# A change to a kernel

A Trainium2 kernel in Tile. Each change is traced through the code before it is run; then its result is given, and at the end why.

## The inputs

From the reference program:

~~~python
D_MODEL = 1024
BATCH = 1
SEQ = 1024
DEPTH = 1
N_META = 16
Q_BLOCK = 128
N_DIFF_HEADS = 4
DIFF_QK_DIM = 64
DIFF_V_DIM = 2 * DIFF_QK_DIM
DIFF_WIDTH = N_DIFF_HEADS * DIFF_V_DIM
N_SB_HEADS = 8
SB_HEAD_DIM = 64
SB_WIDTH = N_SB_HEADS * SB_HEAD_DIM
MIX_WIDTH = DIFF_WIDTH + SB_WIDTH
PROJ_SIZES = (
    N_DIFF_HEADS * 2 * DIFF_QK_DIM,
    N_DIFF_HEADS * 2 * DIFF_QK_DIM,
    N_DIFF_HEADS * DIFF_V_DIM,
    N_SB_HEADS * SB_HEAD_DIM,
    N_SB_HEADS * SB_HEAD_DIM,
    N_SB_HEADS * SB_HEAD_DIM,
)
PROJ_WIDTH = sum(PROJ_SIZES)
D_FF = 2816
CONV_WIDTH = 3
EPS = 1e-6
kernel_name = "hymba_diffattn_stickbreaking_convffn"
_drawn_inputs = setup_inputs
def setup_inputs(seed: int = 0) -> dict:
    key = jax.random.key(seed)
    ks = jax.random.split(key, 16)
    f32 = jnp.float32
    nrm = lambda k, shape, s: jax.random.normal(k, shape, f32) * s
    return {
        "x": nrm(ks[0], (BATCH, SEQ, D_MODEL), 1.0),
        "meta_tokens": nrm(ks[1], (N_META, D_MODEL), 1.0),
        "g_attn": 1.0 + nrm(ks[2], (DEPTH, D_MODEL), 0.02),
        "w_in": nrm(ks[3], (DEPTH, D_MODEL, PROJ_WIDTH), D_MODEL ** -0.5),
        "lam_q1": nrm(ks[4], (DEPTH, DIFF_QK_DIM), 0.1),
        "lam_k1": nrm(ks[5], (DEPTH, DIFF_QK_DIM), 0.1),
        "lam_q2": nrm(ks[6], (DEPTH, DIFF_QK_DIM), 0.1),
        "lam_k2": nrm(ks[7], (DEPTH, DIFF_QK_DIM), 0.1),
        "g_diff": 1.0 + nrm(ks[8], (DEPTH, DIFF_V_DIM), 0.02),
        "g_sb": 1.0 + nrm(ks[9], (DEPTH, SB_HEAD_DIM), 0.02),
        "w_out": nrm(ks[10], (DEPTH, MIX_WIDTH, D_MODEL), MIX_WIDTH ** -0.5),
        "g_ffn": 1.0 + nrm(ks[11], (DEPTH, D_MODEL), 0.02),
        "w_up": nrm(ks[12], (DEPTH, D_MODEL, 2 * D_FF), D_MODEL ** -0.5),
        "conv_w": nrm(ks[13], (DEPTH, CONV_WIDTH, 2 * D_FF), CONV_WIDTH ** -0.5),
        "conv_b": nrm(ks[14], (DEPTH, 2 * D_FF), 0.01),
        "w_down": nrm(ks[15], (DEPTH, D_FF, D_MODEL), D_FF ** -0.5),
        "g_final": 1.0 + nrm(jax.random.fold_in(key, 99), (D_MODEL,), 0.02),
    }
def setup_inputs(seed=0):
    import zlib
    import numpy as np
    out = dict(_drawn_inputs(seed))
    spreads = {}
    factors = {'lam_k1': 3.76,
     'lam_q2': 3.955,
     'g_diff': 5.873,
     'g_sb': 4.522,
     'g_ffn': 4.637,
     'conv_b': 8.0,
     'g_final': 2.858}
    for name, (base, spread) in spreads.items():
        noise = np.random.default_rng([zlib.crc32(name.encode()), seed]).standard_normal(out[name].shape)
        drawn = base * np.exp(spread * noise) if base else spread * noise
        out[name] = __import__('jax').numpy.asarray(drawn.astype(out[name].dtype))
    for name, factor in factors.items():
        out[name] = (out[name] * factor).astype(out[name].dtype)
    return out
~~~

## The kernel

This version passes the check below. Parts that the changes do not touch are left out, as marked.

~~~python
from contextlib import ExitStack
import concourse.bass as bass
import concourse.tile as tile
from concourse import mybir
from concourse._compat import with_exitstack
from concourse.masks import make_identity
F32 = mybir.dt.float32
F32R = mybir.dt.float32r
BF16 = mybir.dt.bfloat16
I32 = mybir.dt.int32
AF = mybir.ActivationFunctionType
ALU = mybir.AluOpType
PSUM = bass.MemoryType.PSUM
DRAM = bass.MemoryType.DRAM
P = 128
D = 1024
SEQ = 1024
META = 16
L = SEQ + META
KT = D // P
NT = SEQ // P
TOK0 = META - 2
NQ = L - TOK0
DFF = 2816
NF = DFF // P
N_DIFF = 4
UNITS = 2 * N_DIFF
LAM_INIT = 0.8 - 0.6
EPS = 1e-6
NEG = -1.0e32
MAGIC = 1597463007.0
HALF = SEQ // 2
SUB = HALF // 2
PLAIN = 3
N_ROWS = 4
N_PAIRS = (NF - N_ROWS) // 2
G_PAIRS = 3
ENTRIES = 12
STAGED = 8
EARLY = 7
B_EARLY = 0
TL = True
A_BUFS = 7
ORDER = ((3, 0), (2, 0), (3, 1), (2, 1), (1, 0), (0, 0), (1, 1), (0, 1))
LATE_TILES = (5, 6, 7, 8)
EARLY_TILES = (3, 4, 0, 1, 2)
OUT_A, OUT_B, OUT_C = range(0, 3), range(3, 6), range(6, 8)
COL = 0.4219
UNIT_D = 21014.0
UNIT_S = 28514.0
PROJ_NS = 32500.0
OUT_NS = 28000.0
AHEAD = 0.05
WINDOW = 6000.0
S_AHEAD = 2
N_LATE = 12
AHEAD_OUT = 2
LOAD_NS = 4000.0
BEHIND = 2
def f(ap):
    return ap.bitcast(F32)
def tok_span(t):
    return (0, META) if t == 0 else (META + P * (t - 1), P)
def q_span(t):
    return (0, 2) if t == 0 else (2 + P * (t - 1), P)
def even_chunks(n, most):
    k = -(-n // most)
    out, at = [], 0
    for i in range(k):
        w = -(-(n - at) // (k - i))
        w += w % 2
        w = min(w, n - at)
        out.append((at, w))
        at += w
    return out
@with_exitstack
def hybrid_block(ctx: ExitStack, tc: tile.TileContext, x, meta, g_attn, w_in, lq1, lk1, lq2, lk2,
                 g_diff, g_sb, w_out, g_ffn, w_up, conv_w, conv_b, w_down, g_final, out):
    nc = tc.nc
    const = ctx.enter_context(tc.tile_pool(name="const", bufs=1))
    banks = ctx.enter_context(ExitStack())
    psum = banks.enter_context(tc.tile_pool(name="psum", bufs=2, space=PSUM))
    dram = ctx.enter_context(tc.tile_pool(name="dram", bufs=1, space=DRAM))
    def bank(tag):
        return psum.tile([P, 512], F32, tag=tag, name=f"ps_{tag}", bufs=2)
    nc.scalar.preload_act_table_set("natural_log_exp_and_others")
    ident = const.tile([P, P], F32, name="ident")
    make_identity(nc, ident)
    eps = const.tile([P, 1], F32, name="eps")
    nc.vector.memset(eps, EPS)
    one_d = const.tile([P, 1], F32, name="one_d")
    nc.vector.memset(one_d, 1.0 / 128.0)
    one_s = const.tile([P, 2], F32, name="one_s")
# ... lines 94 to 96 left out
    gd = const.tile([P, 1], F32, name="gd")
    gs = const.tile([P, 1], F32, name="gs")
    lam2 = const.tile([P, 2], F32, name="lam2")
    lam = const.tile([P, 1], F32, name="lam")
    cw = const.tile([P, 2 * NF, 3], F32, name="cw")
    cb = const.tile([P, 2 * NF], F32, name="cb")
    def small_inputs():
        lams = pr.tile([P, 6, 64], F32, tag="s", name="lams", bufs=3)
        lam4, lamp = lams[:, 0:4], lams[:, 4:6]
        for i, v in enumerate((lq1, lk1, lq2, lk2)):
            nc.sync.dma_start(lam4[:, i, :], v.broadcast_to([P, 64]))
        nc.sync.dma_start(gd, g_diff)
        nc.sync.dma_start(gs[0:64], g_sb)
        nc.sync.dma_start(gs[64:128], g_sb)
        nc.sync.dma_start(cw, conv_w)
        nc.sync.dma_start(cb, conv_b)
        nc.vector.tensor_scalar(gd, gd, 1.0 - LAM_INIT, None, op0=ALU.mult)
        nc.vector.tensor_tensor(lamp, lam4[:, 0::2, :], lam4[:, 1::2, :], op=ALU.mult)
        nc.vector.tensor_reduce(lam2, lamp, axis=mybir.AxisListType.X, op=ALU.add)
        nc.scalar.activation(lam2, lam2, AF.Exp)
        nc.vector.tensor_tensor(lam, lam2[:, 0:1], lam2[:, 1:2], op=ALU.subtract)
        nc.vector.tensor_scalar(lam, lam, -1.0, -LAM_INIT, op0=ALU.mult, op1=ALU.add)
    def rstd(pool, ss, n, tag):
        w = pool.tile([P, 4], F32, tag=tag, name=tag, bufs=4)
        l, y, m, u = (w[:n, i : i + 1] for i in range(4))
        nc.scalar.activation(l, ss, AF.Ln, bias=eps[:n], scale=1.0 / D)
        nc.scalar.activation(y, l, AF.Exp, scale=-0.5)
        nc.vector.tensor_scalar(m, ss, 1.0 / D, EPS, op0=ALU.mult, op1=ALU.add)
        nc.vector.tensor_scalar(u, m, y, y, op0=ALU.mult, op1=ALU.mult)
        nc.vector.tensor_scalar(u, u, -0.5, 1.5, op0=ALU.mult, op1=ALU.add)
        nc.vector.tensor_scalar(m, u, y, None, op0=ALU.mult)
        return m
    def rsqrt_cols(pool, src, scale, n, cols, tag, eps=None):
        w = pool.tile([P, 3, cols], F32, tag=tag, name=tag, bufs=3)
        m, y, u = (w[:n, i, :] for i in range(3))
        if eps is None:
            nc.vector.tensor_scalar(m, src, scale, EPS, op0=ALU.mult, op1=ALU.add)
        else:
            nc.vector.tensor_tensor(m, src, eps, op=ALU.add)
        nc.vector.tensor_scalar(y.bitcast(I32), m.bitcast(I32), 1, None, op0=ALU.logical_shift_right)
        nc.vector.tensor_scalar(y.bitcast(I32), y.bitcast(I32), -1.0, MAGIC, op0=ALU.mult, op1=ALU.add)
        for _ in range(3):
# ... lines 139 to 142 left out
    def transpose_half(src, n, places, tag):
        ps = bank(tag)
        v = ps.rearrange("p (a b) -> p a b", b=P)
        for j in range(4):
            nc.tensor.transpose(v[:, j, :n], src[:n, j * P : (j + 1) * P], ident[:n, :n])
        for hi, lo, c0, r0 in places:
            w = n - r0
            nc.scalar.copy(hi[:, :, c0 : c0 + w], v[:, :, r0:n])
            nc.vector.tensor_tensor(lo[:, :, c0 : c0 + w], v[:, :, r0:n], f(hi)[:, :, c0 : c0 + w], op=ALU.subtract)
    def transpose_split(src, n, places, tags):
        for half in range(2):
            ks = slice(half * 4, half * 4 + 4)
            transpose_half(src[:, 512 * half : 512 * half + 512], n,
                           [(hi[:, ks], lo[:, ks], c0, r0) for hi, lo, c0, r0 in places], tags[half])
    merged = dram.tile([UNITS, P, 2, NQ], F32, name="merged")
    y_rows = dram.tile([NT + 1, P, D], F32, name="y_rows")
    gated = dram.tile([N_ROWS, P, SEQ], F32, name="gated")
    blocks = dram.tile([N_PAIRS, 7, P, HALF], F32, name="blocks")
    down_sums = dram.tile([N_PAIRS, 2, P, D], F32, name="down_sums")
    left, left_out, right, right_a, right_b = (ExitStack() for _ in range(5))
    pw = ctx.enter_context(tc.tile_pool(name="pw", bufs=1, side="left"))
    pl = left.enter_context(tc.tile_pool(name="pl", bufs=1, side="left"))
    pn = ctx.enter_context(tc.tile_pool(name="pn", bufs=1, side="right"))
    pr = right.enter_context(tc.tile_pool(name="pr", bufs=1, side="right"))
    pk_odd = right_a.enter_context(tc.tile_pool(name="pk_odd", bufs=1, side="right"))
    pk_even = right_b.enter_context(tc.tile_pool(name="pk_even", bufs=1, side="right"))
    xT_hi = pl.tile([P, KT, L], F32R, name="xT_hi")
    xT_lo = pl.tile([P, KT, L], F32R, name="xT_lo")
    gains = []
    rows = {}
    def spread_gains():
        row = pr.tile([1, D], F32, tag="aT", name="g_attn_row", bufs=3)
        nc.sync.dma_start(row, g_attn)
        one = pr.tile([1, P], F32, tag="vT", name="one_row", bufs=2)
        nc.vector.memset(one, 1.0)
        for h in range(2):
            ps = bank("tr")
            nc.tensor.matmul(ps, one, row[:, 512 * h : 512 * h + 512], start=True, stop=True)
            gains.append(ps)
    def load_rows(ts_):
        for t in ts_:
            tag, bufs = ("a", A_BUFS) if t < A_BUFS else ("s", 3)
            rows[t] = pr.tile([P, D], F32, tag=tag, name="xt", bufs=bufs)
            nc.sync.dma_start(rows[t][: tok_span(t)[1]], meta if t == 0 else x[P * (t - 1) : P * t, :])
    def first_norm(t):
        t0, n = tok_span(t)
        xt = rows[t]
        ss = pr.tile([P, 1], F32, tag="ss", name="ss", bufs=4)
        junk = pn.tile([P, D], BF16, tag="yb", name="junk")
        nc.scalar.activation(junk[:n], xt[:n], AF.Square, accum_out=ss[:n])
        r = rstd(pr, ss[:n], n, "rs")
        for h, tag in enumerate(("s", "av")):
            hs, ks = slice(512 * h, 512 * h + 512), slice(4 * h, 4 * h + 4)
            nc.vector.scalar_tensor_tensor(xt[:n, hs], xt[:n, hs], r, gains[h][:n], op0=ALU.mult, op1=ALU.mult)
            transpose_half(xt[:, hs], n, [(xT_hi[:, ks], xT_lo[:, ks], t0, 0)], tag)
    table = pr.tile([P, L], F32, name="table")
    def fill_table():
        iota = pr.tile([P, L], I32, tag="s", name="iota", bufs=3)
        nc.gpsimd.iota(iota, pattern=[[1, L]], base=-(L - P), channel_multiplier=-1)
        nc.vector.tensor_copy(table, iota)
        nc.gpsimd.affine_select(table, table, pattern=[[-1, L]], compare_op=ALU.is_ge, fill=NEG, base=L - P, channel_multiplier=1)
    def w_in_tiles():
        for u in range(UNITS):
            i0 = u if u < N_DIFF else 3 * N_DIFF + (u - N_DIFF)
            for i in (i0 + N_DIFF, i0, i0 + 2 * N_DIFF):
                yield w_in[i]
        for u in range(AHEAD_OUT):
            yield w_out[P * u : P * (u + 1), :]
    raw_turn = [0]
    def raw_tile():
        t = pw.tile([P, D], F32, tag=f"raw{raw_turn[0] % 2}", name="raw")
        if 2 * N_PAIRS in sums_at or not sums_at:
            raw_turn[0] += 1
        return t
    sums_at = []
    def down_blocks(src, p, h):
        return [src(p, r).rearrange("p (c x) -> p c x", c=2)[:, :, SUB * h : SUB * h + SUB] for r in range(2)]
    def down_sums_piece():
        if not sums_at:
            sums_at.append(0)
            sums_at.append(None)
        step, b = sums_at
        if step == 2 * N_PAIRS:
            return
        p, h = divmod(step, 2)
        if b is None:
            b = pw.tile([P, 4, SUB], F32, tag=f"raw{1 - raw_turn[0] % 2}", name="down_b")
            for r, s in enumerate(down_blocks(lambda p, r: w_down[P * (N_ROWS + 2 * p + r) : P * (N_ROWS + 2 * p + r + 1), :], p, h)):
                nc.sync.dma_start(b[:, 2 * r : 2 * r + 2], s)
            sums_at[1] = b
            return
        b11, b12, b21, b22 = (b[:, i] for i in range(4))
        nc.gpsimd.tensor_tensor(b11, b12, b11, op=ALU.subtract)
        nc.gpsimd.tensor_tensor(b12, b22, b12, op=ALU.subtract)
        nc.gpsimd.tensor_tensor(b22, b22, b11, op=ALU.subtract)
        nc.gpsimd.tensor_tensor(b21, b21, b22, op=ALU.subtract)
        for r, d in enumerate(down_blocks(lambda p, r: down_sums[p, r], p, h)):
            nc.sync.dma_start(d, b[:, 2 * r : 2 * r + 2])
        sums_at[:] = step + 1, None
    def load_w(src):
        raw = raw_tile()
        nc.sync.dma_start(raw, src)
        if len(w_taken) == 2:
            both = pk_odd.tile([P, 2, D], F32R, tag="k", name="w_v0")
            hi, lo = both[:, 0], both[:, 1]
        else:
            hi = pw.tile([P, D], F32R, tag="wh", name="wh", bufs=2)
            lo = pw.tile([P, D], F32R, tag="wl", name="wl", bufs=2)
        w_taken.append(1)
        nc.scalar.copy(hi, raw)
        nc.gpsimd.tensor_tensor(lo, raw, f(hi), op=ALU.subtract)
        return hi, lo
    w_src, w_ready, w_taken = w_in_tiles(), [], []
    def load_next_w():
        for src in w_src:
            w_ready.append(load_w(src))
            break
    def take_w():
        while len(w_ready) < 2 and len(w_taken) < 3 * UNITS + AHEAD_OUT:
            load_next_w()
        return w_ready.pop(0)
    def proj_pieces(ps, hi, lo, c0, w):
        for kt in range(KT):
            for i, (a, b) in enumerate(((hi, xT_hi), (hi, xT_lo), (lo, xT_hi))):
                nc.tensor.matmul(ps[:, :w], a[:, kt * P : (kt + 1) * P], b[:, kt, c0 : c0 + w],
                                 start=(kt == 0 and i == 0), stop=(kt == KT - 1 and i == 2))
            yield 3 * w * COL
    def evac_stack(ps, dst, c0, w, scale):
        cs = slice(c0, c0 + w)
        for r, s in ((slice(0, 64), 0), (slice(64, 128), 1)):
            nc.scalar.activation(dst[r, s, cs], ps[r, :w], AF.Copy, scale=scale)
        for r, s, q in ((slice(0, 64), 0, slice(64, 128)), (slice(64, 128), 1, slice(0, 64))):
            nc.vector.scalar_tensor_tensor(dst[q, s, cs], ps[r, :w], scale, f(dst)[r, s, cs], op0=ALU.mult, op1=ALU.subtract)
    def project_kq(what, hi_lo, dst, u, c0, w):
        ps = bank("mm")
        yield from proj_pieces(ps, *hi_lo, c0 + (0 if what == "k" else TOK0), w)
        if u:
            down_sums_piece()
        evac_stack(ps, dst, c0, w, 2.0 ** (2 * u - 1) if what == "k" and u < N_DIFF else 1.0)
    def project_v(hi_lo, g, u):
        c0 = tok_span(g[0])[0]
        w = tok_span(g[-1])[0] + tok_span(g[-1])[1] - c0
        vT = pr.tile([P, 400], F32, tag="vT", name="vT", bufs=2)
        ps = bank("mm")
        yield from proj_pieces(ps, *hi_lo, c0, w)
        if u:
            down_sums_piece()
        nc.scalar.copy(vT[:, :w], ps[:, :w])
        return g, c0, vT
    def put_meta_values(src, v, diff):
        if diff:
            v0 = v[:, 0, 0, :]
            nc.gpsimd.memset(f(v0)[:80], 0.0)
            nc.scalar.copy(v0[:META], src[:, 0])
            nc.vector.tensor_tensor(v0[64 : 64 + META], src[:, 0], f(v0)[:META], op=ALU.subtract)
        else:
            v0 = v[:, 0]
            nc.gpsimd.memset(f(v0)[:48], 0.0)
            s4 = v0[:META].rearrange("p h (e d) -> p h e d", d=64)
            nc.scalar.copy(s4[:, :, 0, :], src[:, 0])
            nc.vector.tensor_tensor(s4[:, :, 1, :], src[:, 0], f(s4)[:, :, 0, :], op=ALU.subtract)
        nc.gpsimd.tensor_copy(v0[32 : 32 + META], f(v0)[:META])
    def put_values(g, c0, vT, v, diff):
        for ts_ in (g,) if g[0] else ((0,), g[1:]):
            ps = bank("tr")
            pv = ps.rearrange("p (a b) -> p a b", b=P)
            n = tok_span(ts_[0])[1]
            for j, tt in enumerate(ts_):
                t0 = tok_span(tt)[0] - c0
                nc.tensor.transpose(pv[:n, j, :], vT[:, t0 : t0 + n], ident)
            m = len(ts_)
            kk = slice(ts_[0], ts_[0] + m)
            src = pv[:n, :m, :]
            if diff:
                d_hi, d_lo = v[:n, kk, 0, :], v[:n, kk, 1, :]
            else:
                s4 = v[:n, kk].rearrange("p k h (e d) -> p k h e d", d=64)
                d_hi, d_lo = s4[:, :, :, 0, :], s4[:, :, :, 1, :]
                src = src.rearrange("p k (h d) -> p k h d", d=64)
            if ts_ == (0,):
                put_meta_values(src, v, diff)
                continue
            nc.scalar.copy(d_hi, src)
            nc.vector.tensor_tensor(d_lo, src, f(d_hi), op=ALU.subtract)
    units = {}
    done = {"scored": 0, "weighed": 0, "jobs": 0}
    def first_unit():
        kz = pk_even.tile([P, 2, L], F32R, tag="k", name="kz")
        qz = pk_even.tile([P, 2, NQ], F32R, tag="q", name="qz")
        v = pk_even.tile([P, NT + 1, 2, P], F32R, tag="v", name="v")
        load_rows((0, 1))
        spread_gains()
        load_rows((2,))
        load_next_w()
        load_rows((3,))
        load_next_w()
        load_rows((4, 5, 6))
        copied = None
        for i, g in enumerate(((0, 1, 2), (3, 4, 5), (6, 7, 8))):
            for t in g:
                first_norm(t)
            if i == 0:
                wk, wq = w_ready
                w_ready.clear()
                load_next_w()
                load_rows((7, 8))
            k0 = tok_span(g[0])[0]
            w = tok_span(g[-1])[0] + P - k0
            yield from project_kq("k", wk, kz, 0, k0, w)
            q0 = max(0, k0 - TOK0)
            yield from project_kq("q", wq, qz, 0, q0, w - (k0 + TOK0 if i == 0 else 0))
            if i == 2:
                units[0] = {"k": kz, "q": qz}
            if i == 0:
                wv = w_ready.pop()
                small_inputs()
                fill_table()
            fresh = yield from project_v(wv, g, 0)
            if copied:
                put_values(*copied, v, True)
                yield 300.0
            copied = fresh
        put_values(*copied, v, True)
        units[0]["v"] = v
        yield 300.0
    def project(u):
        diff = u < N_DIFF
        pk = pk_odd if u % 2 else pk_even
        yield lambda: u < 2 or done["scored"] >= u - 1
        kz = pk.tile([P, 2, L], F32R, tag="k", name="kz")
        qz = pk.tile([P, 2, NQ], F32R, tag="q", name="qz")
        wk = take_w()
        wq = take_w()
        for c0, w in even_chunks(L, 512):
            yield from project_kq("k", wk, kz, u, c0, w)
        wv = take_w()
        for c0, w in even_chunks(NQ, 512):
            yield from project_kq("q", wq, qz, u, c0, w)
        units[u] = {"k": kz, "q": qz}
        yield lambda: u < 2 or done["weighed"] >= u - 1
        v = pk.tile([P, NT + 1, 2, P], F32R, tag="v", name="v")
        copied = None
        for g in ((0, 1, 2, 3), (4, 5, 6), (7, 8)):
            fresh = yield from project_v(wv, g, u)
            if copied:
                put_values(*copied, v, diff)
                yield 327.0
            copied = fresh
        put_values(*copied, v, diff)
        units[u]["v"] = v
        yield 218.0
    pe_last = [None]
    def score_bank(t, m, i, z):
        qz, qs, kz, cq = z
        c, n = q_span(t)
        c0, w = even_chunks(META + P * t, 512)[i]
        wide = 256 if t == 1 else w
        ps = bank("s")
        nc.tensor.matmul(ps[:n, :wide], qz[:, m, c : c + n], kz[:, m, c0 : c0 + wide], start=True, stop=False)
        pe_last[0] = nc.tensor.matmul(ps[:n, :wide], qs[:, m, c - cq : c - cq + n], kz[:, m, c0 : c0 + wide], start=False, stop=True)
        return ps, c0, w, 2 * wide * COL
    def a_tile():
        return pr.tile([P, L], F32, tag="a", name="a", bufs=A_BUFS)
    def s_tile():
        return pr.tile([P, L + 1], F32, tag="s", name="s", bufs=3)
    sums = {}
    def diff_tile(t, u, z, found):
        n = q_span(t)[1]
        keys = META + P * t
        tab0 = L - keys if t else L - P - TOK0
        es = [a_tile(), s_tile()]
        s0 = sums[u][:n, t : t + 1]
        st = pr.tile([P, 8], F32, tag="st", name="st", bufs=4)
        s1, ratio = st[:n, 6:7], st[:n, 7:8]
        for m in range(2):
            s = es[m]
            least = 3.0e38
            for i in range(len(even_chunks(keys, 512))):
                ps, c0, w, cost = score_bank(t, m, i, z)
                at = st[:n, 3 * m + i : 3 * m + i + 1]
                nc.vector.tensor_tensor_reduce(
                    s[:n, c0 : c0 + w], ps[:n, :w], table[:n, tab0 + c0 : tab0 + c0 + w],
                    scale=-(2.0 ** (-2 * (u + 1))), scalar=least, op0=ALU.add, op1=ALU.min, accum_out=at)
                least = at
# ... lines 427 to 432 left out
    def stick_tile(t, m, z, found):
# ... lines 434 to 445 left out
        for dst, fill in ((s, 1.0), (b, 0.0)):
            nc.gpsimd.affine_select(dst[:n, d0 : d0 + dn], dst[:n, d0 : d0 + dn], pattern=[[-1, dn]], compare_op=ALU.is_gt,
                                    fill=fill, base=off, channel_multiplier=1)
        nc.gpsimd.memset(s[:n, keys : keys + 1], 1.0)
        rev = slice(keys - 1, None, -1)
        nc.vector.tensor_tensor_scan(s[:n, rev], s[:n, rev], s[:n, rev], 1.0, op0=ALU.mult, op1=ALU.bypass)
        (nc.gpsimd if t else nc.vector).tensor_tensor(b[:n, :keys], b[:n, :keys], s[:n, 1 : keys + 1], op=ALU.mult)
        found.append((t, b))
    jobs = []
    for u in range(UNITS):
        todo = [(c, m) for c, m in ORDER if m == 0 or u >= N_DIFF]
        for c, m in todo:
            ts_ = [2 * c + 1, 2 * c + 2] if c else [0, 1, 2]
            jobs.append({"u": u, "c": c, "m": m, "ts": ts_, "cq": q_span(ts_[0])[0], "w": sum(q_span(t)[1] for t in ts_),
                         "tiles": [], "scored": False, "last": (c, m) == todo[-1]})
    def score_strand():
        swapped = {}
        for job in jobs:
            u, cq, w = job["u"], job["cq"], job["w"]
            kz, qz = units[u]["k"], units[u]["q"]
            if u < N_DIFF and u not in sums:
                sums[u] = pr.tile([P, NT + 1], F32, tag="sums", name="sums", bufs=2)
                nc.gpsimd.memset(sums[u], 1.0)
            if (u, cq) not in swapped:
                qs = pr.tile([P, 2, 258], F32R, tag="qs", name="qs", bufs=3)
                nc.sync.dma_start(f(qs)[0:64, :, :w], f(qz)[64:128, :, cq : cq + w])
                nc.sync.dma_start(f(qs)[64:128, :, :w], f(qz)[0:64, :, cq : cq + w])
                swapped[u, cq] = qs
            z = (qz, swapped[u, cq], kz, cq)
            for t in job["ts"]:
                if u < N_DIFF:
                    yield from diff_tile(t, u, z, job["tiles"])
                else:
                    yield from stick_tile(t, job["m"], z, job["tiles"])
            job["scored"] = True
            if job["last"]:
                done["scored"] = u + 1
            yield 0.0
    pending = []
    def rounds_of(job):
        last = job["tiles"][-1][0]
        if job["tiles"][0][0] == 0:
            return [(0,), (1,), (2,)]
        return [(k, k + 1) for k in range(1, last - 1, 2)] + [(last, last - 1), (0,)]
    def turn(job, ks):
        tiles, cq, w, diff = job["tiles"], job["cq"], job["w"], job["u"] < N_DIFF
        ps = bank("tr")
        aT = pr.tile([P, 2, 512], F32R, tag="aT", name="aT", bufs=3)
        first = []
        for j, kt in enumerate(ks):
            kk0, kn = tok_span(kt)
            for t, a in tiles:
                if kt <= t:
                    qq, qn = q_span(t)
                    at = j * w + qq - cq
                    first.append(at)
                    pe_last[0] = nc.tensor.transpose(ps[:kn, at : at + qn], a[:qn, kk0 : kk0 + kn], ident[:qn, :qn])
        f0, end = min(first), w * len(ks)
        if ks == (0,):
            nc.gpsimd.memset(f(aT)[: job["meta"], 0, :w], 0.0)
            nc.scalar.copy(aT[:META, 0, :w], ps[:META, :w])
            nc.vector.tensor_tensor(aT[32 : 32 + META, 0, :w], ps[:META, :w], f(aT)[:META, 0, :w], op=ALU.subtract)
            if diff:
                nc.gpsimd.tensor_copy(aT[64 : 64 + META, 0, :w], f(aT)[:META, 0, :w])
        else:
            if f0:
                nc.gpsimd.memset(f(aT)[:kn, :, :f0], 0.0)
            nc.scalar.copy(aT[:kn, 0, f0:end], ps[:kn, f0:end])
            nc.vector.tensor_tensor(aT[:kn, 1, f0:end], ps[:kn, f0:end], f(aT)[:kn, 0, f0:end], op=ALU.subtract)
        pending.append((job, ks, aT))
        return 109.0 * len(first)
    def multiply():
        job, ks, aT = pending.pop(0)
        w, head, diff = job["w"], job["m"], job["u"] < N_DIFF
        if "av" not in job:
            job["av"] = bank("av")
        av, v = job["av"], units[job["u"]]["v"]
        cost = 0.0
        for part in range(2):
            for j, kt in enumerate(ks):
                kn = tok_span(kt)[1] if kt else job["meta"]
                for vi, ai in job["todo"] if kt else ((0 if diff else head, 0),):
                    if ai == part:
                        pe_last[0] = nc.tensor.matmul(av[:, :w], v[:kn, kt, vi, :], aT[:kn, ai, j * w : (j + 1) * w],
                                                      start=job["count"] == 0, stop=job["count"] == job["products"] - 1)
                        job["count"] += 1
                        cost += w * COL
        if job["count"] == job["products"]:
            weighed(job)
        return cost
    norms = []
    outs = {}
    def weighed(job):
        u, c, m, w, av = job["u"], job["c"], job["m"], job["w"], job["av"]
        if m == 0:
            o = pn.tile([P, 342], F32, tag="o", name="o", bufs=4)[:, :w]
            outs[c] = (job["cq"], w, o, job["ts"])
        o = outs[c][2]
        if u < N_DIFF:
            nc.scalar.copy(o, av[:, :w])
        else:
            tmp = pn.tile([64, 258], F32, tag="sq", name="tmp", bufs=2)
            nc.scalar.copy(tmp[:, :w], av[64:128, :w])
            nc.vector.tensor_tensor(o[64 * m : 64 * m + 64], av[0:64, :w], tmp[:, :w], op=ALU.add)
        if (u < N_DIFF or m == 1) and c % 2 == 0:
            norms.append((u, [outs.pop(c + 1), outs.pop(c)]))
        if job["last"]:
            done["weighed"] = u + 1
        done["jobs"] += 1
    def weigh_strand():
        for job in jobs:
            while pending and not job["scored"]:
                yield multiply()
            diff, head = job["u"] < N_DIFF, job["m"]
            job["todo"] = ((0, 0), (1, 0), (0, 1)) if diff else ((head, 0), (head, 1))
            job["meta"] = 64 + META if diff else 32 + META
            job["products"] = job["tiles"][-1][0] * len(job["todo"]) + 1
            job["count"] = 0
# ... lines 564 to 570 left out
    def norm_strand():
        for _ in range(2 * UNITS):
            u, chunks = norms.pop(0)
            diff = u < N_DIFF
            heads = 1 if diff else 2
            g = gd if diff else gs
            t0 = min(min(ts_) for *_, ts_ in chunks)
            cols = {t: slice(heads * (t - t0), heads * (t - t0 + 1)) for *_, ts_ in chunks for t in ts_}
            ms = bank("av")
            for cq, w, o, ts_ in chunks:
                sq = pn.tile([P, 258], F32, tag="sq", name="sq", bufs=2)
                nc.scalar.activation(sq[:, :w], o, AF.Square)
                for t in ts_:
                    at = q_span(t)[0] - cq
                    nc.tensor.matmul(ms[:, cols[t]], sq[:, at : at + P], one_d if diff else one_s, start=True, stop=True)
            n = heads * len(cols)
            if diff:
                s0 = sums[u][:, t0 : t0 + n]
                ep = pn.tile([P, 5], F32, tag="ep", name="ep", bufs=2)[:, :n]
                nc.vector.scalar_tensor_tensor(ep, s0, EPS, s0, op0=ALU.mult, op1=ALU.mult)
                y = rsqrt_cols(pn, ms[:, :n], None, P, n, "hn", ep)
            else:
                y = rsqrt_cols(pn, ms[:, :n], 1.0, P, n, "hn")
            yb = pn.tile([P, 10, 64], F32, tag="yb", name="yb")
# ... lines 595 to 598 left out
            for cq, w, o, ts_ in chunks:
# ... lines 600 to 605 left out
                mc = pn.tile([P, 2, 258], F32R, tag="mc", name="mc", bufs=2)
                nc.scalar.copy(mc[:, 0, :w], o)
                nc.gpsimd.tensor_tensor(mc[:, 1, :w], o, f(mc)[:, 0, :w], op=ALU.subtract)
                nc.sync.dma_start(merged[u, :, :, cq : cq + w], f(mc)[:, :, :w])
                for t in ts_:
# ... lines 611 to 613 left out
    def load_raw(src):
        raw = raw_tile()
        nc.sync.dma_start(raw, src)
        return raw
    def load_split(src, tag, raw=None):
        raw = load_raw(src) if raw is None else raw
        bufs = {"wu": (3, 3), "wd": (2, 1)}.get(tag, (2, 2))
        hi = room[tag].tile([P, D], F32R, tag=tag + "h", name=tag + "h", bufs=bufs[0])
        lo = room[tag].tile([P, D], F32R, tag=tag + "l", name=tag + "l", bufs=bufs[1])
        nc.scalar.copy(hi, raw)
        nc.gpsimd.tensor_tensor(lo, raw, f(hi), op=ALU.subtract)
        return hi, lo
    def load_out(us, tag):
        return [load_split(w_out[P * u : P * (u + 1), :], tag) for u in us]
    def resid(t):
        return room["accm"][:2] if t == 0 else room["acc"][:, t - 1, :]
    def load_merged(t, us):
        c, n = q_span(t)
        mt = room["wd"].tile([P, 3, 2, P], F32R, tag="mt", name="mt", bufs=3)
        if t == 0:
            nc.gpsimd.memset(f(mt)[:, : len(us), 0, :34], 0.0)
        for s in range(2):
            dst = f(mt)[:, : len(us), s, :n] if t else f(mt)[:, : len(us), 0, 32 * s : 32 * s + n]
            nc.sync.dma_start(dst, merged[us[0] : us[-1] + 1, :, s, c : c + n].rearrange("u p c -> p u c"))
        if us[0] == 0:
            nc.sync.dma_start(resid(t), x[P * (t - 1) : P * t, :] if t else meta[TOK0:META, :])
        return mt
    def out_meta(us, wo, mt):
        for h in range(2):
# ... lines 643 to 649 left out
            if us is OUT_C:
                low = pn.tile([P, 2, 258], F32, tag="mc", name="low", bufs=2).rearrange("p a b -> p (a b)")[:2, :512]
                nc.scalar.copy(low, room["accm"][32:34, hs])
                nc.vector.tensor_tensor(resid(0)[:, hs], resid(0)[:, hs], low, op=ALU.add)
        if us is OUT_C:
            square_sum(0)
    def square_sum(t):
        n = q_span(t)[1]
        junk = pn.tile([P, D], BF16, tag="yb", name="junk")
        nc.scalar.activation(junk[:n], resid(t), AF.Square, accum_out=room["ss"][:n, t : t + 1])
    def out_tile(t, us, wo, mt):
        n = q_span(t)[1]
        for h in range(2):
# ... lines 663 to 669 left out
            nc.vector.tensor_tensor(resid(t)[:, hs], resid(t)[:, hs], ps[:n], op=ALU.add)
        if us is OUT_C:
            square_sum(t)
    visits = [(us, t) for us, ts_ in ((OUT_A, LATE_TILES + EARLY_TILES), (OUT_B, LATE_TILES), (OUT_C, LATE_TILES),
                                      (OUT_B, EARLY_TILES), (OUT_C, EARLY_TILES)) for t in ts_]
    fetched = []
    def there(k):
        us, t = visits[k]
        return all((u, t) in merged_at for u in us)
    def fetch_until(k):
        while len(fetched) <= min(k, len(visits) - 1) and there(len(fetched)):
            us, t = visits[len(fetched)]
            fetched.append(load_merged(t, us))
    visit = [0]
    def out_part(us, wo, ts_):
        for t in ts_:
            k = visit[0]
            visit[0] += 1
            assert visits[k] == (us, t)
            if k >= len(fetched):
                yield lambda: there(k)
                fetch_until(k)
                yield LOAD_NS
            fetch_until(k + 2)
            yield from out_tile(t, us, wo, fetched[k]) if t else out_meta(us, wo, fetched[k])
    def out_strand():
        while len(w_ready) < AHEAD_OUT:
            load_next_w()
        raw = load_raw(w_out[P * AHEAD_OUT : P * (AHEAD_OUT + 1), :])
        left.close()
        pacc = ctx.enter_context(tc.tile_pool(name="pacc", bufs=1, side="left", reuse_waits="tile"))
        room["acc"] = pacc.tile([P, NT, D], F32, name="acc")
        room["w"] = pw
        room["wd"] = left_out.enter_context(tc.tile_pool(name="pwd", bufs=1, side="left", reuse_waits="tile"))
        room["ss"] = pn.tile([P, NT + 1], F32, name="ss")
        nc.gpsimd.memset(room["ss"], 1.0)
        wa = w_ready + [load_split(None, "wd", raw)]
        room["accm"] = room["wd"].tile([34, D], F32, tag="wdh", name="accm", bufs=2)
        nc.gpsimd.memset(room["accm"], 0.0)
        yield from out_part(OUT_A, wa, LATE_TILES)
        yield lambda: done["weighed"] >= UNITS - 1
        right_b.close()
        room["wu"] = left_out.enter_context(tc.tile_pool(name="pwu", bufs=1, side="left", reuse_waits="tile"))
        wb = load_out(OUT_B, "wu")
        yield from out_part(OUT_A, wa, EARLY_TILES)
        wc = load_out(OUT_C, "w")
        yield from out_part(OUT_B, wb, LATE_TILES + EARLY_TILES[:B_EARLY])
        yield from out_part(OUT_C, wc, LATE_TILES)
        room["late"] = True
        yield from out_part(OUT_B, wb, EARLY_TILES[B_EARLY:])
        yield from out_part(OUT_C, wc, EARLY_TILES[:2])
        room["middle"] = True
        yield from out_part(OUT_C, wc, EARLY_TILES[2:])
    def fill_strand():
        yield from first_unit()
        for u in range(1, UNITS):
            yield from project(u)
        yield from out_strand()
    S, W, N, F = score_strand(), weigh_strand(), norm_strand(), fill_strand()
    marks = []
    at = {"att": 0.0, "fill": 0.0, "gate": lambda: True, "mark": None}
    def fill_one():
        if not at["gate"]():
            return False
        got = next(F, None)
        at["gate"] = got if callable(got) else (lambda: got is not None)
        if not callable(got) and got is not None:
            at["fill"] += got
        return got is not None
    def attend(cost):
        at["att"] += cost or 0.0
        if cost:
            marks.append((at["att"], pe_last[0]))
# ... lines 743 to 747 left out
        while at["fill"] < share:
            if at["mark"] is None:
                ok = fill_one()
            else:
                with tc.issue_after(at["mark"].ins):
                    ok = fill_one()
            if not ok:
                break
    late = 0
    for i, job in enumerate(jobs):
        while job["u"] not in units or "q" not in units[job["u"]]:
            assert fill_one()
        for ahead in jobs[i : i + 1 + S_AHEAD]:
# ... lines 761 to 767 left out
        while done["jobs"] == i:
            attend(next(W))
            k += 1
            if late and (k >= N_LATE or done["jobs"] > i):
                late = 0
                attend(next(N))
# ... lines 774 to 779 left out
    while "late" not in room:
        assert fill_one()
    right_a.close()
    right.close()
    right_f, right_g, left_s = ExitStack(), ExitStack(), ExitStack()
    pd = ctx.enter_context(tc.tile_pool(name="pd", bufs=1, side="right", reuse_waits="tile"))
    pf = right_f.enter_context(tc.tile_pool(name="pf", bufs=1, side="right", reuse_waits="tile"))
    yh, yl = zip(*[[pf.tile([P, KT, HALF + 2], F32R, name=f"y{p}{h}") for p in "hl"] for h in range(2)])
    pg = right_g.enter_context(tc.tile_pool(name="pg", bufs=1, side="right", reuse_waits="tile"))
    gb = pg.tile([P, D], F32, tag="gb", name="g_ffn_b")
    nc.sync.dma_start(gb, g_ffn.broadcast_to([P, D]))
    def second_norm(ts_):
        t0, n = min(ts_), len(ts_)
        r = rsqrt_cols(pn, room["ss"][:, t0 : t0 + n], 1.0 / D, P, n, "hn")
        for t in ts_:
            c, m = q_span(t)
            yn = pg.tile([P, D], F32, tag="yn", name="yn", bufs=2)
# ... lines 797 to 803 left out
    def split_w(pool, tags, src, bufs):
        hi = pool.tile([P, D], F32R, tag=tags[0], name=tags[0], bufs=bufs)
        lo = pool.tile([P, D], F32R, tag=tags[1], name=tags[1], bufs=bufs)
        w = src.shape[-1]
        nc.scalar.copy(hi[:, :w], src)
        nc.gpsimd.tensor_tensor(lo[:, :w], src, f(hi)[:, :w], op=ALU.subtract)
        return hi, lo
    def conv(c, src, fc):
        n = c.shape[-1]
        taps = [src[:, j : j + n] if len(src.shape) == 2 else src[:, :, j : j + n] for j in range(3)]
        nc.scalar.activation(c, taps[2], AF.Identity, bias=cb[:, fc : fc + 1], scale=cw[:, fc, 2:3])
        for j in (1, 0):
            nc.vector.scalar_tensor_tensor(c, taps[j], cw[:, fc, j : j + 1], c, op0=ALU.mult, op1=ALU.add)
    def plain_chunk(ff, wts, h, s):
        cs = []
        for fc, (hi, lo), tag, ctag, bufs in ((ff, wts[0], "s", "o", 4), (NF + ff, wts[1], "av", "mc", 2)):
# ... lines 820 to 826 left out
            c = pn.tile([P, 342], F32, tag=ctag, name="c", bufs=bufs)[:, :SUB]
# ... lines 828 to 832 left out
        at = HALF * h + SUB * s
# ... lines 834 to 840 left out
    def plain_weights(ff, last):
        ws = []
        for i in range(2):
            raw = load_raw(w_up[NF * i + ff])
            pool, tags, bufs = (pw, ("wh", "wl"), 2) if last and i else (pd, ("dh", "dl"), 3)
            ws.append(split_w(pool, tags, raw, bufs))
        return ff, ws
# ... lines 848 to 851 left out
    for args in plain:
        plain_chunk(*args, 1, 0)
    right_g.close()
    left_out.close()
    ps_ = left_s.enter_context(tc.tile_pool(name="ps", bufs=1, side="left", reuse_waits="tile"))
    s1, s2, s4 = ([ps_.tile([P, KT // 2, HALF + 2], F32R, name=f"s{i}{p}") for p in "hl"] for i in (1, 2, 4))
# ... lines 858 to 861 left out
    HD = D // 2
    def block_sums(t):
        n, c = (P, q_span(t)[0]) if t else (2, 0)
        r0 = load_rows_of_y(y_rows[t, :n, :], n, "ta")
        r1 = load_rows_of_y(y_rows[t + NT // 2, P - n :, :], n, "tb")
        sa = pw.tile([P, D], F32, tag="wh", name="sa", bufs=2)[:n]
        sb = pw.tile([P, D], F32, tag="wl", name="sb", bufs=2)[:n]
        lo, hi = slice(0, HD), slice(HD, D)
        nc.vector.tensor_tensor(sa[:, lo], r1[:, lo], r1[:, hi], op=ALU.add)
        nc.vector.tensor_tensor(sa[:, hi], sa[:, lo], r0[:, lo], op=ALU.subtract)
        nc.vector.tensor_tensor(sb[:, hi], r0[:, hi], sa[:, hi], op=ALU.subtract)
        for (dst, src) in ((s1, sa[:, lo]), (s2, sa[:, hi]), (s4, sb[:, hi])):
            transpose_half(src, n, [(dst[0], dst[1], c, 0)], "tr")
    def block_difference(t):
        n, c = (P, q_span(t)[0]) if t else (2, 0)
        r = pw.tile([P, D], F32, tag="wl", name="rd", bufs=2)[:n]
        nc.sync.dma_start(r[:, :HD], y_rows[t, :n, :HD])
        nc.sync.dma_start(r[:, HD:], y_rows[t + NT // 2, P - n :, :HD])
        nc.vector.tensor_tensor(r[:, :HD], r[:, :HD], r[:, HD:], op=ALU.subtract)
        transpose_half(r[:, :HD], n, [(s3[0], s3[1], c, 0)], "tr")
    def load_rows_of_y(src, n, tag):
        rows = ps_.tile([P, D], F32, tag=tag, name="rows")[:n]
        nc.sync.dma_start(rows, src)
        return rows
    def sums(*ts_):
        for t in ts_:
            block_sums(t)
    def differences(*ts_):
        for t in ts_:
            block_difference(t)
# ... lines 892 to 909 left out
    differences(0)
    banks.close()
    psx = banks.enter_context(tc.tile_pool(name="psx", bufs=1, space=PSUM, reuse_waits="tile"))
    def pair():
        return psx.tile([P, 2, 512], F32, tag="x", name="x", bufs=4)[:, :, : SUB + 2]
    raws = {}
    def load_up(ff):
        g, u = load_raw(w_up[ff]), load_raw(w_up[NF + ff])
        ta = ps_.tile([P, D], F32, tag="ta", name="ta")
        tb = ps_.tile([P, D], F32, tag="tb", name="tb")
        lo, hi = slice(0, HD), slice(HD, D)
        nc.gpsimd.tensor_tensor(ta[:, lo], u[:, lo], g[:, lo], op=ALU.subtract)
        nc.gpsimd.tensor_tensor(tb[:, hi], u[:, hi], u[:, lo], op=ALU.subtract)
        nc.gpsimd.tensor_tensor(tb[:, lo], u[:, hi], ta[:, lo], op=ALU.subtract)
        nc.gpsimd.tensor_tensor(ta[:, hi], g[:, hi], tb[:, lo], op=ALU.subtract)
        raws[ff] = (g, tb, ta, u[:, hi])
    entries = [(ff, i) for ff in range(PLAIN, NF) for i in range(4)]
    ready = {}
    def prepare(k):
        if k < len(entries):
            ff, i = entries[k]
            if i == 0:
                load_up(ff)
            ready[k] = split_w(pd, ("dh", "dl"), raws[ff][i], 3)
    def product(x, w, at, y, start, stop):
        for kt in range(KT // 2):
            ks = slice(at + kt * P, at + (kt + 1) * P)
            for i, (a, b) in enumerate(((0, 0), (0, 1), (1, 0))):
                for s in range(2):
                    nc.tensor.matmul(x[:, s], w[a][:, ks], y[b][:, kt, SUB * s : SUB * s + SUB + 2],
                                     start=start and kt == 0 and i == 0, stop=kt == KT // 2 - 1 and i == 2,
                                     skip_group_check=not (start and stop))
    def kept(x, pool, tag, bufs):
        t = pool.tile([P, 2, SUB + 2], F32, tag=tag, name="kept", bufs=bufs)
        return t, nc.scalar.copy(t, x)
    def gate(ff, cg, cu, h):
        silu = nc.scalar.activation(cg[:, h], cg[:, h], AF.Silu)
        nc.vector.tensor_tensor(cg[:, h], cg[:, h], cu[:, h], op=ALU.mult)
        if ff < N_ROWS:
            nc.sync.dma_start(gated[ff, :, HALF * h : HALF * h + HALF], flat(cg[:, h]))
        elif ((ff - N_ROWS) % 2, h) in BLOCKS:
            put_block(ff, BLOCKS[(ff - N_ROWS) % 2, h], cg[:, h])
        return silu
    BLOCKS = {(0, 0): 0, (1, 0): 1, (1, 1): 5}
    def flat(v):
        return v.rearrange("p s c -> p (s c)")
    def put_block(ff, i, src):
        nc.sync.dma_start(blocks[(ff - N_ROWS) // 2, i], flat(src))
    def gated_sums(ff, before, cg, cu):
        (a11, a21), (a12, a22) = ([flat(t[:, h]) for h in range(2)] for t in (before, cg))
        s3, s1 = (flat(cu[:, h]) for h in range(2))
        nc.vector.tensor_tensor(s3, a11, a21, op=ALU.subtract)
        put_block(ff, 3, cu[:, 0])
        nc.vector.tensor_tensor(s1, a21, a22, op=ALU.add)
        put_block(ff, 4, cu[:, 1])
        nc.vector.tensor_tensor(a11, s1, a11, op=ALU.subtract)
        put_block(ff, 2, before[:, 0])
        nc.vector.tensor_tensor(a12, a12, a11, op=ALU.subtract)
        put_block(ff, 6, cg[:, 0])
    prepare(0)
    prepare(1)
    rest = sums_of = before = None
    for ff in range(PLAIN, NF):
        k = 4 * (ff - PLAIN)
        pool, tag, bufs = (pw, "wh", 2) if ff % 3 else (ps_, "cg", 1)
        cg = pool.tile([P, 2, 2, SUB], F32, tag=tag, name="cg", bufs=bufs)
        cu = pw.tile([P, 2, 2, SUB], F32, tag="wl", name="cu", bufs=2)
# ... lines 977 to 981 left out
        if rest:
            with tc.issue_after(copied.ins):
                rest()
        product(y, w, HD, a12, True, True)
# ... lines 986 to 990 left out
        u2, copied = kept(x, pn, "mc", 2)
        with tc.issue_after(copied.ins):
            conv(cg[:, 0], y, ff)
        product(z, w, HD, s3, True, False)
# ... lines 995 to 1004 left out
        if sums_of:
            gated_sums(*sums_of)
            sums_of = None
        prepare(k + 5)
        w = ready.pop(k + 3)
# ... lines 1010 to 1012 left out
        def rest(ff=ff, cg=cg, cu=cu, v=v):
            last = gate(ff, cg, cu, 1)
            conv(cu[:, 0], v, NF + ff)
            return last, gate(ff, cg, cu, 0)
        if ff >= N_ROWS and (ff - N_ROWS) % 2:
            sums_of = ff, before, cg, cu
        before = cg
    right_f.close()
    ph = ctx.enter_context(tc.tile_pool(name="ph", bufs=1, side="right", reuse_waits="tile"))
    lower, upper = slice(0, HD), slice(HD, D)
    groups = [range(p, min(p + G_PAIRS, N_PAIRS)) for p in range(0, N_PAIRS, G_PAIRS)]
    steps = [(i, p) for group in groups for i in range(7) for p in group]
    steps += [(i, N_PAIRS + r) for r in range(N_ROWS) for i in range(2)]
    taken, pi = {}, []
    def take(k):
# ... lines 1028 to 1030 left out
        raw = ph.tile([P, D], F32, tag="raw", name="down_raw", bufs=STAGED)
        if q < N_PAIRS:
            ff = N_ROWS + 2 * q
            b11, b12, b21, b22 = (w_down[P * r : P * (r + 1), cs] for r in (ff, ff + 1) for cs in (lower, upper))
# ... lines 1035 to 1037 left out
        else:
            ff = q - N_PAIRS
            nc.sync.dma_start(raw, w_down[P * ff : P * (ff + 1), :] if i else gated[ff])
        at = k % ENTRIES
        pool, tags, bufs = (pd, ("dh", "dl"), 3) if at < 3 else (ph, ("eh", "el"), EARLY - 3) if at < EARLY else (pi[0], ("ih", "il"), ENTRIES - EARLY)
        hi, lo = (pool.tile([P, D], F32R, tag=tag, name=tag, bufs=bufs) for tag in tags)
        taken[k] = hi, lo
        nc.scalar.copy(hi, raw)
        for engine, cs in ((nc.gpsimd, lower), (nc.vector, upper)):
            engine.tensor_tensor(lo[:, cs], raw[:, cs], f(hi)[:, cs], op=ALU.subtract)
    def bank_of(tag):
        return psd.tile([P, 512], F32, tag=tag, name=f"ps_{tag}", bufs=4)
    def add(t, cs, ps):
        h = resid(t)
        nc.vector.tensor_tensor(h[:, cs], h[:, cs], ps, op=ALU.add)
    half_nt = NT // 2
    CHAINS = (("x", True, 0, lower), ("y", True, 0, lower), ("x", False, half_nt, lower), ("y", True, half_nt, upper),
# ... lines 1055 to 1058 left out
    gated_sums(*sums_of)
    banks.close()
    left_s.close()
    pi.append(ctx.enter_context(tc.tile_pool(name="pi", bufs=1, side="left", reuse_waits="tile")))
    for k in range(EARLY, ENTRIES):
        take(k)
    psd = banks.enter_context(tc.tile_pool(name="psd", bufs=1, space=PSUM, reuse_waits="tile"))
    with tc.issue_after(silus[0].ins), tc.issue_after(silus[1].ins):
        nc.scalar.preload_act_table_set("natural_log_exp_and_others")
    k = 0
# ... lines 1069 to 1087 left out
    gb = pw.tile([P, D], F32, tag="wh", name="g_final_b", bufs=2)
    nc.sync.dma_start(gb, g_final.broadcast_to([P, D]))
    rows = [(*taken[k + 2 * r], *taken[k + 2 * r + 1]) for r in range(N_ROWS)]
    for t in range(1, NT + 1):
# ... lines 1092 to 1099 left out
        ss = pn.tile([P, 1], F32, tag="ssf", name="ssf", bufs=4)
        junk = pn.tile([P, D], BF16, tag="yb", name="junk")
# ... lines 1102 to 1106 left out
def kernel(**inputs):
    import numpy as _np
    import concourse.bacc as _bacc
    import concourse.tile as _tile
    from concourse import mybir as _mybir
    from concourse.bass_utils import run_bass_kernel_spmd as _run
    a = {k: _np.asarray(v) for k, v in inputs.items()}
    laid = {
# ... lines 1115 to 1134 left out
    for name, v in laid.items():
        v = _np.ascontiguousarray(v)
        arrays[f"in_{name}"] = v
        args.append(nc.dram_tensor(f"in_{name}", v.shape, _mybir.dt.from_np(v.dtype), kind="ExternalInput").ap())
    args.append(nc.dram_tensor("out_0", (SEQ, D), _mybir.dt.float32, kind="ExternalOutput").ap())
# ... lines 1140 to 1144 left out
~~~

## The check

Each version is built for the chip and then run in the instruction-level simulator with its race detector on. The run must end, and the outputs must be finite and agree with the reference within bounds. A version can fail by a data race, a semaphore race, a deadlock, NaN or inf, wrong values, a read of memory that it has not written, or a refusal by the build. The simulator fills memory that was never written with NaN and refuses most reads of bytes that still belong to an earlier tile. Tile gives a tile its slot at its first write; tiles of one tag take their slots in the order in which the code first writes them, while other ready work may be reordered; a deadlock over slots is found when the kernel is built.

## Change 1, to the kernel above

~~~diff
--- before.py
+++ after.py
@@ -217,12 +217,12 @@
     sums_at = []
     def down_blocks(src, p, h):
         return [src(p, r).rearrange("p (c x) -> p c x", c=2)[:, :, SUB * h : SUB * h + SUB] for r in range(2)]
-    def down_sums_piece():
+    def down_sums_piece(after=None):
         if not sums_at:
             sums_at.append(0)
             sums_at.append(None)
         step, b = sums_at
-        if step == 2 * N_PAIRS:
+        if step == 2 * N_PAIRS or (b is None) != (after is None):
             return
         p, h = divmod(step, 2)
         if b is None:
@@ -231,11 +231,14 @@
                 nc.sync.dma_start(b[:, 2 * r : 2 * r + 2], s)
             sums_at[1] = b
             return
+        adds = ExitStack()
+        adds.enter_context(tc.issue_after(after))
         b11, b12, b21, b22 = (b[:, i] for i in range(4))
         nc.gpsimd.tensor_tensor(b11, b12, b11, op=ALU.subtract)
         nc.gpsimd.tensor_tensor(b12, b22, b12, op=ALU.subtract)
         nc.gpsimd.tensor_tensor(b22, b22, b11, op=ALU.subtract)
         nc.gpsimd.tensor_tensor(b21, b21, b22, op=ALU.subtract)
+        adds.close()
         for r, d in enumerate(down_blocks(lambda p, r: down_sums[p, r], p, h)):
             nc.sync.dma_start(d, b[:, 2 * r : 2 * r + 2])
         sums_at[:] = step + 1, None
@@ -276,17 +279,13 @@
     def project_kq(what, hi_lo, dst, u, c0, w):
         ps = bank("mm")
         yield from proj_pieces(ps, *hi_lo, c0 + (0 if what == "k" else TOK0), w)
-        if u:
-            down_sums_piece()
         evac_stack(ps, dst, c0, w, 2.0 ** (2 * u - 1) if what == "k" and u < N_DIFF else 1.0)
-    def project_v(hi_lo, g, u):
+    def project_v(hi_lo, g):
         c0 = tok_span(g[0])[0]
         w = tok_span(g[-1])[0] + tok_span(g[-1])[1] - c0
         vT = pr.tile([P, 400], F32, tag="vT", name="vT", bufs=2)
         ps = bank("mm")
         yield from proj_pieces(ps, *hi_lo, c0, w)
-        if u:
-            down_sums_piece()
         nc.scalar.copy(vT[:, :w], ps[:, :w])
         return g, c0, vT
     def put_meta_values(src, v, diff):
@@ -357,7 +356,7 @@
                 wv = w_ready.pop()
                 small_inputs()
                 fill_table()
-            fresh = yield from project_v(wv, g, 0)
+            fresh = yield from project_v(wv, g)
             if copied:
                 put_values(*copied, v, True)
                 yield 300.0
@@ -383,7 +382,7 @@
         v = pk.tile([P, NT + 1, 2, P], F32R, tag="v", name="v")
         copied = None
         for g in ((0, 1, 2, 3), (4, 5, 6), (7, 8)):
-            fresh = yield from project_v(wv, g, u)
+            fresh = yield from project_v(wv, g)
             if copied:
                 put_values(*copied, v, diff)
                 yield 327.0
@@ -505,11 +504,13 @@
             nc.gpsimd.memset(f(aT)[: job["meta"], 0, :w], 0.0)
             nc.scalar.copy(aT[:META, 0, :w], ps[:META, :w])
             nc.vector.tensor_tensor(aT[32 : 32 + META, 0, :w], ps[:META, :w], f(aT)[:META, 0, :w], op=ALU.subtract)
+            down_sums_piece()
             if diff:
                 nc.gpsimd.tensor_copy(aT[64 : 64 + META, 0, :w], f(aT)[:META, 0, :w])
         else:
             if f0:
-                nc.gpsimd.memset(f(aT)[:kn, :, :f0], 0.0)
+                cleared = nc.gpsimd.memset(f(aT)[:kn, :, :f0], 0.0)
+                down_sums_piece(cleared.ins)
             nc.scalar.copy(aT[:kn, 0, f0:end], ps[:kn, f0:end])
             nc.vector.tensor_tensor(aT[:kn, 1, f0:end], ps[:kn, f0:end], f(aT)[:kn, 0, f0:end], op=ALU.subtract)
         pending.append((job, ks, aT))
~~~

### Trace

1. The hunks in order.
   - `down_sums_piece(after=None)`: new argument, and an early return when `(b is None) != (after is None)`.
   - The four GpSimd subtractions on `b` (tag `raw0` or `raw1` of `pw`) run inside `tc.issue_after(after)`, closed before the two stores to `down_sums`.
   - `project_kq` and `project_v` lose their calls; `project_v` loses parameter `u`.
   - `first_unit` and `project` call `project_v(wv, g)`.
   - `turn`: a plain call after the meta subtract for `ks == (0,)`, and `down_sums_piece(cleared.ins)` after the memset of `aT` where `f0` is nonzero.

2. Names. Both `project_v` calls have two arguments, and its body no longer reads `u`. `project_kq` keeps `u` for its scale. `ExitStack` is imported. `cleared` is assigned on the line above its use. The form `.ins` is the one used by `tc.issue_after(copied.ins)` (a ScalarE result) and `at["mark"].ins` (a TensorE result); here the result is that of a GpSimd memset. `issue_after` adds edges for traced instructions on that engine, and all four subtractions are on GpSimd. The edge therefore has the engine it needs.

3. Does the toggle ever reach the adds with `after` None? With `b` None, only a plain call passes and it loads. With `b` set, only a call with `after` passes and it adds. So `issue_after(None)` cannot occur, and a load never overwrites a held `b`.

4. Which turns make which call? For c = 3, `ts = [7, 8]`, `w = 256`, and the rounds are (1,2), (3,4), (5,6), (8,7), (0,). In the first three, tile 7 starts at column 0, so `f0 = 0` and nothing is called. In (8,7), kt = 8 takes only t = 8 at column 128, and kt = 7 starts at 256; `f0 = 128`, an add call. Then (0,) is a load call. c = 2 and c = 1 behave alike. For c = 0 the rounds are (0,), (1,), (2,): a load call, then `f0 = 2`, an add call, then `f0 = 130`, an add call.

5. Are all steps finished? `N_PAIRS = (22 - 4) // 2 = 9`, so 18 steps are needed, and `down_sums` would hold unwritten bytes otherwise.
   - A diff unit runs c = 3, 2, 1, 0. c3: add refused, load. c2: add, load. c1: add, load. c0: load refused, add at (1,), then the add at (2,) is refused. That is 3 steps, ending with `b` None. Four units give 12.
   - A stick unit runs c = 3, 2, 3, 2, 1, 0, 1, 0. Loads happen at the first five jobs, each added at the next job, the fifth at c0's (1,). Then c1 refuses its add and loads, and the last c0 adds. That is 6 steps.
   - 12 + 6 = 18, reached in unit 4's last job. The next call sees `step == 18` and returns.
   
   The index `divmod(17, 2)` is (8, 1), the last half of the last pair. The rows of `w_down` reach 4 + 16 + 1 = 21, inside 22 blocks. Every half of every `down_sums[p, r]` is stored. The `weigh_strand` lines that call `turn` are left out; `rounds_of` prints the rounds this count uses.

6. Is the count complete before the output strand depends on `raw` alternating? `project(7)` gates on `done["scored"] >= 6` and later `done["weighed"] >= 6`, so unit 4 is weighed before `out_strand` starts. At that point `2 * N_PAIRS in sums_at` holds and `raw_tile` alternates again. The held `raw` of `out_strand` is thus in the ordinary two-slot regime.

7. Could `b` and a weight's raw tile collide in a slot? Before the first call, each `raw_tile` takes `raw{turn % 2}` and steps the turn. Say the turn is then s: the last raw sits in `raw{1 - s}`. The first `down_sums_piece` call, even one refused for its toggle, has already filled `sums_at`, so the turn freezes at s. Weight tiles use `raw{s}`, `b` uses `raw{1 - s}`. The first `b` waits for the last raw's readers, the copy and the GpSimd subtract that `load_w` wrote before. After step 18, the first weight uses `raw{s}` and the next `raw{1 - s}`, behind the final stores of `b`. Sizes agree: 4 × 256 fp32 is the 1024 of `raw`. No collision follows.

8. Could a cycle over slots form? The first `b` may wait for a raw whose copy waits for a `wh` slot, freed when earlier projection products have run. Those products need weights and `xT`, never `b`. The adds wait for `b` and follow the memset. The memset waits for an `aT` slot, freed by the products of an older turn, which also never read `b`. The new edge runs from add to memset, and the memset precedes the add in the text, so it points backwards only. A later load of `b` waits for the store of the previous `b`, and that store for its adds, all written earlier. The chain has no return arc.

9. Is there a risk from the queue order? On GpSimd the neighbours are the `aT` memset before the adds and later work after them; a late `b` could hold that queue up. On SP the store waits for the adds while `qs` loads may be behind it. The adds need only a load written at an earlier turn and the memset of step 8, whose products belong to turns already scored. Delay is possible; a mutual wait is not found.

10. Are the accesses themselves ordered? The removed calls carried no explicit waits. The load, adds and stores touch one Tile tile and the DRAM tile `down_sums`, so Tile tracks the read-after-write and slot release. The NoSync edge adds ordering and removes none. The Trainium skill's GPSIMD page warns that consecutive Pool instructions are no barrier between cores reading each other's partitions; here each add reads and writes the same partitions, so each core stays on its own 16. Operands are SBUF only, legal for GpSimd.

11. Are the values altered? The four formulas keep their order: b11 becomes b12 − b11, then b12 becomes b22 − b12, b22 subtracts the new b11, b21 subtracts the new b22. The stores follow all four. `w_down` is an input, so loading it at another time yields the same data. The readers in `take` are left out, but they come after the attention loop, and step 5 has every byte stored by then.

12. Weighing. The riskiest new dependence is that the number of pieces now hangs on the turns with `f0` and the meta turns; the count of step 5, 12 + 6 = 18 by unit 4, closes it. Next is the backward edge on GpSimd, closed in step 8. No fault is found in printed lines, so the forecast is that the version should pass, with residual doubt about the builder's scheduling of the new edges.

Verdict before the run: it passes the check (chance of passing: 87 in 100).

### Result

The version passed the check.

## Why change 1 passed

A near version deadlocked:

~~~text
DeadlockException: Deadlock detected!
Tile raw_9757 (needed by I-9758, InstDMACopy from kernel.py::617) is waiting for a slot of tag 'raw1' of pool 'pw' (bufs=1); all of that tag's slots are held by raw_9755.
If the tiles on a line above must be live at the same time, raise bufs= for their tag or give some of them another tag.
  line 1141, in kernel: with _tile.TileContext(nc, schedule_with_timeline_sim=TL) as tc:
~~~

From that version to this one:

~~~diff
--- before.py
+++ after.py
@@ -218,10 +218,10 @@
     def down_blocks(src, p, h):
         return [src(p, r).rearrange("p (c x) -> p c x", c=2)[:, :, SUB * h : SUB * h + SUB] for r in range(2)]
-    def down_sums_piece(after):
+    def down_sums_piece(after=None):
         if not sums_at:
             sums_at.append(0)
             sums_at.append(None)
         step, b = sums_at
-        if step == 2 * N_PAIRS:
+        if step == 2 * N_PAIRS or (b is None) != (after is None):
             return
         p, h = divmod(step, 2)
@@ -505,4 +505,5 @@
             nc.scalar.copy(aT[:META, 0, :w], ps[:META, :w])
             nc.vector.tensor_tensor(aT[32 : 32 + META, 0, :w], ps[:META, :w], f(aT)[:META, 0, :w], op=ALU.subtract)
+            down_sums_piece()
             if diff:
                 nc.gpsimd.tensor_copy(aT[64 : 64 + META, 0, :w], f(aT)[:META, 0, :w])
@@ -510,6 +511,5 @@
             if f0:
                 cleared = nc.gpsimd.memset(f(aT)[:kn, :, :f0], 0.0)
-                if diff:
-                    down_sums_piece(cleared.ins)
+                down_sums_piece(cleared.ins)
             nc.scalar.copy(aT[:kn, 0, f0:end], ps[:kn, f0:end])
             nc.vector.tensor_tensor(aT[:kn, 1, f0:end], ps[:kn, f0:end], f(aT)[:kn, 0, f0:end], op=ALU.subtract)
~~~

The easiest place to break is the piece count, because `raw_tile` advances `raw_turn` only when `2 * N_PAIRS in sums_at or not sums_at`. Unless step 18 is reached, every later raw tile gets one tag with `bufs=1`. `load_up` then takes `g, u = load_raw(w_up[ff]), load_raw(w_up[NF + ff])` and reads both, so the second waits for a slot that the first holds.

The near version called `down_sums_piece(cleared.ins)` only under `if f0` and `if diff`: five calls a diff unit (c = 3, 2, 1 once, c = 0 twice), 20 over four units. Each step takes a load call and an add call, so it ended at step 10 of 18. Its message, `raw_9757` waiting for `raw1` held by `raw_9755`, with the DMA I-9758 right after, fits two raw loads in a row; `load_up` is likely the pair, since the message does not name it.

Here the plain `down_sums_piece()` loads at the meta turns and the call without `if diff` adds at the memset turns. That gives 3 steps a diff unit and 6 in unit 4: 12 + 6 = 18, so the alternation resumes before `out_strand`. The rule comes from the code; the slot limit is in the message.

The trace in hindsight. The forecast was right, for the real reason. Step 5 decided it: its count of 12 + 6 = 18 recounts from `ORDER`, `rounds_of` and the toggle. Step 6 tied that count to `raw_tile` alternating again before `out_strand`, though it did not name `load_up`, where two raws must be live together. Step 5 relied on the left-out `weigh_strand` lines calling `turn` in the order of `rounds_of`, and said so. The pass settles the doubt of steps 8, 9 and 12: the build found no slot cycle, and the run ended with the new edges. It does not show anything about a chip.

To carry over. When a side job's calls move to other places and its finished counter also switches a tag rotation back on, count the calls that pass on every trip and check that the counter reaches its end before two tiles of that rotation must be live together.
